# A change to a kernel

A Trainium2 kernel in raw Bass. Each change is traced through the code before it is run; then its result is given, and at the end why.

## The inputs

From the reference program:

~~~python
D_MODEL = 2048
BATCH = 1
SEQ = 128
DEPTH = 1
DEC_BATCH = 1
DEC_SEQ = 512
PAST_LEN = 128
GRID_W = 64
N_HEADS = 12
HEAD_DIM = 128
D_ATTN = N_HEADS * HEAD_DIM
D_SSM = 512
SSM_GROUP = 16
N_GROUPS = D_SSM // SSM_GROUP
STATE_DIM = 64
D_MIX = D_ATTN + D_SSM
D_IN = 3 * D_ATTN + D_SSM
WIN_H = 8
WIN_W = 16
Q_COL_BLOCK = 16
K_COL_BLOCK = 32
N_COL_BLOCKS = GRID_W // Q_COL_BLOCK
CTX_Q_BLOCK = 128
N_EXPERTS = 16
EXPERT_FF = 1024
CAPACITY_FACTOR = 2
EPS = 1e-6
NEG_INF = -1e30
kernel_name = "hymba_natten_s5_ec_diffusion_step"
~~~

The reference program's inputs, by name, type and shape:

~~~text
x_prompt: float32 [1, 128, 2048]
x_sample: float32 [1, 512, 2048]
cache_k: float32 [1, 1, 128, 12, 128]
cache_v: float32 [1, 1, 128, 12, 128]
state_ssm_re: float32 [1, 1, 2, 32, 64]
state_ssm_im: float32 [1, 1, 2, 32, 64]
c: float32 [1, 2048]
c_ctx: float32 [2048]
w_ada: float32 [1, 2048, 12288]
b_ada: float32 [1, 12288]
norm1_g: float32 [1, 2048]
norm2_g: float32 [1, 2048]
w_in: float32 [1, 2048, 5120]
q_norm_g: float32 [1, 128]
k_norm_g: float32 [1, 128]
rel_pos_bias: float32 [1, 12, 15, 31]
ssm_a_re: float32 [1, 2, 32, 64]
ssm_a_im: float32 [1, 2, 32, 64]
ssm_log_dt: float32 [1, 2, 32]
ssm_b_re: float32 [1, 2, 32, 64, 16]
ssm_b_im: float32 [1, 2, 32, 64, 16]
ssm_c_re: float32 [1, 2, 32, 16, 64]
ssm_c_im: float32 [1, 2, 32, 16, 64]
ssm_d: float32 [1, 512]
w_glu: float32 [1, 512, 512]
b_glu: float32 [1, 512]
w_out: float32 [1, 2048, 2048]
w_router: float32 [1, 2048, 16]
w_expert_gate: float32 [1, 16, 2048, 1024]
w_expert_up: float32 [1, 16, 2048, 1024]
w_expert_down: float32 [1, 16, 1024, 2048]
~~~

## The kernel

This version passes the check below. Parts that the changes do not touch are left out, as marked.

~~~python
from contextlib import ExitStack, contextmanager
import math
import numpy as np
import concourse.bass as bass
from concourse import mybir
F32 = mybir.dt.float32
U32 = mybir.dt.uint32
ALU = mybir.AluOpType
ACT = mybir.ActivationFunctionType
AX = mybir.AxisListType.X
P = 128
D = 2048
KT = D // P
N_CTX = 128
N_LAT = 512
TOK = N_CTX + N_LAT
TT = TOK // P
GRID_W = 64
ROWS = N_LAT // GRID_W
HEADS = 12
HD = 128
D_ATTN = HEADS * HD
D_SSM = 512
STATE = 64
SSM_C = 16
MIX_T = (D_ATTN + D_SSM) // P
EXPERTS = 16
FF = 1024
CAP_L = 2 * N_LAT // EXPERTS
CAP_C = 2 * N_CTX // EXPERTS
SLOTS = CAP_L + CAP_C
EPS = 1e-6
NEG = -1e30
RPB_W = 31
RPB_H = 15
SPAN = 7 * RPB_W + 32 + 16
RPB_PAD = 16
BANK = 512
ADA_RING = 4
ADA_PIECES = 16
KEY_START = [0, 64, 192, 256]
VARIANT = [0, 1, 1, 2]
# ... lines 43 to 49 stand in the diff
LATE_ALL = 16 * 16
LATE_SUMS = {3: 0, 6: 1, 8: 2, 11: 3}
HALF_T = TOK // 2
# ... lines 53 to 58 stand in the diff
    def mark(self, ins):
        ins.then_inc(self.sem, 1)
        self.k += 1
    def wait(self):
        self.eng.wait_ge(self.sem, self.base + self.k)
    def link(self, ins):
        self.mark(ins)
        self.wait()
# ... lines 67 to 74 left out
def trunk_step(nc, t, out):
    ctx = ExitStack()
    with ctx:
# ... lines 78 to 80 left out
        def sem(name):
            return ctx.enter_context(nc.semaphore(name))
        def free_sem(name, start=START):
# ... lines 84 to 86 left out
        def apart(eng):
            eng.sem_inc(s_steps, 1)
# ... lines 89 to 95 stand in the diff
        consts = sb("consts", [P, 352])
        ident, ones = consts[:, 0:128], consts[:, 128:256]
        masks = consts[:, 256:352].rearrange("p (v k) -> p v k", v=3)
        hT_ = sb("hT_", [P, KT * TOK])
        hT = hT_[:, :].rearrange("p (k t) -> p k t", k=KT)
        mixT_ = sb("mixT_", [P, (MIX_T + 1) * TOK])
# ... lines 102 to 113 left out
        scale1 = sb("scale1", [P, 32])
        shift1 = sb("shift1", [P, 32])
        small = sb("small", [P, 64])
        sel = sb("sel", [P, 2])
        work = sb("work", [P, 31240])
# ... lines 119 to 121 left out
        def take(n, parts=P):
            a = used[0]
            used[0] += n
            assert used[0] <= 31240, used[0]
            return work[0:parts, a:a + n]
# ... lines 127 to 152 left out
        BT = take(2048).rearrange("p (e n) -> p e n", e=16)
        W = take(16 * 144).rearrange("p (d i j c) -> p d i j c", d=2, i=8, j=9)
# ... lines 155 to 223 left out
        x1 = hT_[:, :].rearrange("p (t d) -> p t d", t=TT)
        at(late_end)
        gate1 = [take(1024).rearrange("p (c n) -> p c n", c=2)]
        channel_rows = take(BANK, 20)
# ... lines 228 to 233 left out
        top_v = take(SLOTS, 16)
        top_i = take(SLOTS, 16).bitcast(U32)
        top_a = take(2 * SLOTS, 16).bitcast(U32)
        top_f = take(SLOTS, 16)
# ... lines 238 to 240 left out
        gated = [take(512) for _ in range(2)]
# ... lines 242 to 257 stand in the diff
                          (diag[:, 48:64], 15, 16)]
        def router(c, k):
            if c == 0:
                return w_r[:, k, :]
            at_, first, _ = [s for s in context_router if s[1] <= k < s[2]][0]
            return at_[:, 16 * (k - first):16 * (k - first) + 16]
        BLOCKS = [(0, 0), (0, 1), (0, 2), (0, 3), (1, 0), (1, 1), (1, 2), (1, 3), (2, 0), (2, 1), (2, 2), (2, 3),
                  (3, 0), (3, 1), (3, 2), (3, 3), (4, 0), (4, 1), (4, 2), (4, 3)]
        junk = mixT_[:, HEADS * TOK:HEADS * TOK + BANK]
# ... lines 267 to 286 stand in the diff
        s_steps = sem("s_steps")
# ... lines 288 to 290 left out
        s_xa = sem("s_xa")
# ... lines 292 to 314 left out
        s_late_out = sem("s_late_out")
# ... lines 316 to 382 left out
        s_ex = sem("s_ex")
# ... lines 384 to 393 left out
        s_x1 = free_sem("s_x1")
        s_n2load = sem("s_n2load")
# ... lines 396 to 402 stand in the diff
        s_nmx = sem("s_nmx")
# ... lines 404 to 406 left out
        s_top = sem("s_top")
        s_topT = sem("s_topT")
# ... lines 409 to 419 stand in the diff
        s_ye = free_sem("s_ye")
# ... lines 421 to 423 left out
        s_logged, LOGGED = s_pT, 5 * HEADS
        s_partial, PARTIAL = s_pTev, 5 * HEADS
# ... lines 426 to 432 stand in the diff
        y_out, new_k, new_v, st_re, st_im = (out[n] for n in ("y", "new_k", "new_v", "st_re", "st_im"))
# ... lines 434 to 439 left out
        ORDER = [0, 1, 8, 2, 3, 9, 4, 5, 10, 6, 7, 11]
# ... lines 441 to 443 left out
        def used_up_to(r):
            return r + 1 if r < 8 else r - (r - 8) % 12 + USED[(r - 8) % 12] + 1
# ... lines 446 to 456 left out
        def late_source(m):
            col = 2 * D + m // 16 * BANK
            return w_ada_v[:, m % 16, col:col + BANK]
        def combined(h, n):
            return 5 * h + n
# ... lines 462 to 468 stand in the diff
            first = KEY_START[a]
            if first % P == 0:
                local = [(64, first // P, 0, P), (64 + P, first // P + 1, 0, P)]
# ... lines 472 to 477 left out
        def _(sp):
# ... lines 479 to 631 left out
            def piece(e, j, r):
                dst = w_ring[r % RING]
                if j < 8:
                    n = 4 // NEAR
                    src = (w_gate_v, w_up_v)[j % 2][:, bass.ds(e, 1), n * (j // 2):n * (j // 2) + n]
                    src = src.rearrange("p e b i n -> p (e b) (i n)")
                    dst = dst.rearrange("p (b n) -> p b n", b=n)
                else:
                    src = w_down_v[:, bass.ds(e, 1), j - 8, :].rearrange("p e n -> p (e n)")
                sp.dma_start(dst, src).then_inc(s_w[r % RING], 16)
# ... lines 642 to 645 left out
            sp.dma_start(x1, t["x"].rearrange("(t p) d -> p t d", p=P)).then_inc(s_xre, 16)
            for m in range(LATE_HEADS, LATE_HEADS + 4):
                late(m)
# ... lines 649 to 705 stand in the diff
        @block.scalar
        def _(act):
# ... lines 708 to 710 left out
            act.dma_start(prow[26:58, :], t["b_ada"][0, 0:2 * D].rearrange("(r n) -> r n", n=P)).then_inc(s_small, 16)
# ... lines 712 to 1037 left out
            def table(func):
# ... lines 1039 to 1046 stand in the diff
                if beside is not None:
                    evacuated(beside)
# ... lines 1049 to 1055 stand in the diff
                    act.wait_ge(s_logit, tt)
                act.activation(partial_logits, bank(7, P, tt * P) if tt < 4 else bank(1, P), ACT.Copy).then_inc(s_partial, 1)
            def exponential(tt):
# ... lines 1059 to 1161 stand in the diff
                return pe.transpose(dst, src, ident[0:parts, 0:parts])
# ... lines 1163 to 1165 left out
            turn(bank(7, 32, 64), crow, 32).then_inc(s_pt, 1)
# ... lines 1167 to 1580 left out
            for tt in range(TT):
                out_tile(0, tt, [k for k in range(8, MIX_T) if k != last_head])
                pe.wait_ge(s_o, 5 * last_head + tt + 1)
# ... lines 1584 to 1593 stand in the diff
                pe.matmul(bank(7, 32), ones, shift1[:, :], start=True, stop=True).then_inc(s_columns, 1)
            def turned_block(i):
                tt, n = BLOCKS[i]
                pe.wait_ge(s_x1, START + 5 * n + tt + 1)
# ... lines 1598 to 1600 left out
                    pe.wait_ge(s_lated, LATE_ALL)
# ... lines 1602 to 1608 stand in the diff
                pe.wait_ge(s_h2Tev, i + 1)
                if n == 0 and tt:
# ... lines 1611 to 1616 stand in the diff
                                     start=(n == 0 and tt in (0, 4)), stop=(n == 3), skip_group_check=True)
                last.then_inc(s_logged, 1)
            def logits(tt):
                pe.wait_ge(s_x1, START + 16)
                pe.wait_ge(s_partial, PARTIAL + tt + 1)
# ... lines 1622 to 1627 stand in the diff
                    pe.wait_ge(s_aff, tt + 1)
                    last = turn(bank(2, P, P * tt)[0:EXPERTS, :], aff[:, tt, :])
                last.then_inc(s_affT, 1)
            for n in range(1, 3):
                w_out_landed(2 * n)
                for tt in range(TT):
                    pe.wait_ge(s_x1, START + 5 * n + tt - 4)
# ... lines 1635 to 1660 left out
            for tt in range(1, 4):
                for s in range(5):
# ... lines 1663 to 1665 left out
                    if i:
# ... lines 1667 to 1672 stand in the diff
            logged_block(14)
            last_tile(4, range(3, 5))
# ... lines 1675 to 1680 stand in the diff
# ... lines 1681 to 1687 left out
# ... lines 1688 to 1719 stand in the diff
                    for f in range(8):
                        opens = k == 0 and (f == 0 or (f == 6 and u == 0))
                        for h in range(2):
                            last = pe.matmul(hidden_at(u, f)[64 * h:64 * h + 64, :],
# ... lines 1724 to 1732 stand in the diff
                        pe.wait_ge(s_ye, START + 6 * (e - 1) + 2 * c + 2)
                    for g, first, n, col in ((0, 0, 32, c), (1, 32, 32, c), (2, 64, 16, c), (3, 32 * c, 32 if c < 2 else 16, 3)):
                        last = pe.matmul(bank(3 + c)[32 * g:32 * g + n, :], actT[s][:, k, first:first + n],
# ... lines 1736 to 1772 stand in the diff
                for g, first, n, col in ((0, 0, 32, c), (1, 32, 32, c), (2, 64, 16, c), (3, 32 * c, 32 if c < 2 else 16, 3)):
                    last = pe.matmul(dst[32 * g:32 * g + n, :], actT[1][:, k, first:first + n],
                                     w[:, k % 2, col * BANK:(col + 1) * BANK], start=(k == 0), stop=(k == 7))
                return last
# ... lines 1777 to 1786 stand in the diff
        @block.vector
        def _(dve):
            ch = Chain(dve, s_dve)
            TT_, TS_, STT = dve.tensor_tensor, dve.tensor_scalar, dve.scalar_tensor_tensor
# ... lines 1791 to 2032 left out
            def normed(h):
                dve.wait_ge(s_root, h + 1)
                dve.wait_ge(s_comb, combined(h, 5))
                if h:
                    dve.wait_ge(s_knT, h)
                ch.mark(dve.reciprocal(query_scale, query_rms))
                ch.link(dve.reciprocal(rstd, rstd))
                STT(kT, keys, k_gain, rstd, ALU.mult, ALU.mult).then_inc(s_kn, 1)
# ... lines 2041 to 2127 left out
            def gain(n, tt):
# ... lines 2129 to 2133 left out
                TT_(xs_, xs_, buf, ALU.add).then_inc(s_x1, 1)
            def rooted(tt):
                dve.wait_ge(s_ss2, START + 15 + tt + 1)
                dve.tensor_reduce(stat[:, tt, 0:1], ssq[:, tt, :], AX, ALU.add).then_inc(s_ssum, 1)
                dve.wait_ge(s_nroot, 2 + tt + 1)
                root = dve.reciprocal(stat[:, tt, 1:2], stat[:, tt, 5:6])
                root.then_inc(s_rstd, 1)
                dve.wait_ge(s_rstd, RSTD + tt + 1)
# ... lines 2142 to 2158 stand in the diff
                    last = dve.tensor_reduce(shift_sums[:, c, :], product, AX, ALU.add)
# ... lines 2160 to 2174 stand in the diff
            def soft(tt):
                dve.wait_ge(s_logit, tt + 1)
                ch.link(STT(aff[:, tt, :], bank(0, 16, 16 * tt), stat[:, tt, 1:2], bias_rows[:, 0 if tt < 4 else 1, :],
                            ALU.mult, ALU.add))
                dve.tensor_reduce(stat[:, tt, 2:3], aff[:, tt, :], AX, ALU.max, negate=True).then_inc(s_nmx, 1)
# ... lines 2180 to 2234 left out
            ch.link(dve.tensor_copy(affT[:, N_LAT:TOK], bank(3, P)[0:EXPERTS, :]))
            for k in range(CAP_C // 8):
# ... lines 2237 to 2266 stand in the diff
                dst = actT[s].rearrange("p k s -> p (k s)")
                dve.wait_ge(s_sg, 2 * e + 1)
                TT_(dst[:, 0:6 * SLOTS], bank(2, 6 * SLOTS), act_g[:, 0:6 * SLOTS], ALU.mult).then_inc(s_hh, 1)
                dve.wait_ge(s_sg, 2 * e + 2)
                TT_(dst[:, 6 * SLOTS:8 * SLOTS], bank(1, 2 * SLOTS, 2 * SLOTS), act_g[:, 6 * SLOTS:8 * SLOTS], ALU.mult)\
                    .then_inc(s_hh, 1)
            def last_result(e, s):
                dve.wait_ge(s_added, START + e)
                for j in range(3):
# ... lines 2276 to 2279 left out
                    rows, cols = slice(32 * j, min(32 * j + 32, SLOTS)), slice(3 * BANK, 4 * BANK)
# ... lines 2281 to 2283 left out
            def result(e, s):
                dve.wait_ge(s_added, START + e)
# ... lines 2286 to 2304 stand in the diff
            ch = Chain(pool, s_pool)
# ... lines 2306 to 2424 left out
            for h in range(HEADS):
                bias(h)
                late(LATE_STEP * h, 8)
                if h + 1 < HEADS:
# ... lines 2429 to 2457 stand in the diff
                pool.wait_ge(s_scat, 16 * e)
                apart(pool)
                pool.sem_inc(s_added, 1)
                for half, done in enumerate((3, 6)):
                    pool.wait_ge(s_ye, START + 6 * e + done)
                    apart(pool)
                    pool.indirect_dma_start(y_out.rearrange("t (h d) -> (t h) d", h=2),
# ... lines 2465 to 2490 stand in the diff
def kernel(**inputs):
# ... lines 2492 to 2498 left out
    first = [_np.maximum(q - 8, 0), q, _np.minimum(q + 8, 16)]
# ... lines 2500 to 2532 left out
~~~

## The check

Each version is built for the chip and then run in the instruction-level simulator with its race detector on. The run must end, and the outputs must be finite and agree with the reference within bounds. A version can fail by a data race, a semaphore race, a deadlock, NaN or inf, wrong values, a read of memory that it has not written, or a refusal by the build. The simulator fills memory that was never written with NaN and refuses most reads of bytes that still belong to an earlier tile. The race detector takes semaphore waits and drains, with what follows from them, as order. Queue order serves between TensorE's matmuls and transposes, except in the row-tile case below; on another engine it does not order a compute instruction's write after an earlier compute instruction's read, whatever the distance. It also counts as data races, when nothing orders them, two engines on one PSUM bank and 32-partition quadrant, reads included; two matmuls from different row tiles of one tiling mode into one bank and quadrant; and two Pool instructions in which different Q7 cores both read or both write the same 16 partitions, the cores being counted from each operand's start partition. A wait on an engine's compute instruction covers its earlier compute instructions. Most reads of SBUF or PSUM bytes last written under another tensor's name are refused, padding included.

## Change 1, to the kernel above

~~~diff
--- before.py
+++ after.py
@@ -43,7 +43,7 @@
 SSM_FIRST, SSM_EACH = 4, 6
 BIAS_OFF = [16, 8, 0]
 START = 12
-RING_SLOTS = 8
+RING_SLOTS = 7
 LATE_PAIRS = 8
 LATE_STEP = 12
 LATE_HEADS = LATE_STEP * HEADS
@@ -53,6 +53,9 @@
 RAW = 5
 PRODUCTS = 7
 NEAR = 4
+BATCH = 8
+BY_VECTOR, BY_SCALAR, BY_POOL = range(0, 40), range(40, CAP_L), range(CAP_L, SLOTS)
+INDEX_BOUND = "the table's entries are masked to the range of the columns"
 class Chain:
     def __init__(self, eng, sem):
         self.eng, self.sem, self.base, self.k = eng, sem, 0, 0
@@ -89,7 +92,6 @@
         mod_d = nc.dram_tensor("mod_rows", (2, 6 * D), F32, kind="Internal").ap()
         u_d = nc.dram_tensor("u_rows", (TOK, D_SSM), F32, kind="Internal").ap()
         k_d = nc.dram_tensor("k_lags", (4, SSM_C, 8, 240), F32, kind="Internal").ap()
-        h2_d = nc.dram_tensor("h2_rows", (TOK, D), F32, kind="Internal").ap()
         PS = ctx.enter_context(nc.psum_tensor("PS", [P, 8 * BANK], F32))
         def bank(b, n=BANK, at=0):
             return PS[:, b * BANK + at:b * BANK + at + n]
@@ -242,16 +244,18 @@
         w_r = take(256).rearrange("p (k e) -> p k e", k=KT)
         aff = take(TT * 16).rearrange("p (t e) -> p t e", t=TT)
         stat = take(40).rearrange("p (t n) -> p t n", t=TT)
-        h2 = [work[:, i * D:(i + 1) * D] for i in range(2)]
+        tokens_lat = work[:, 0:KT * N_LAT].rearrange("p (k t) -> p k t", k=KT)
+        tokens_ctx = hT_[:, 0:KT * N_CTX].rearrange("p (k t) -> p k t", k=KT)
+        def tokens_of(tt, ks):
+            return tokens_lat[:, ks, tt * P:(tt + 1) * P] if tt < 4 else tokens_ctx[:, ks, :]
         def x1T(i):
-            b = i % 4
-            first = 4 * b if b < 3 else HEADS + 1
-            return mixT_[:, first * TOK:(first + 4) * TOK].rearrange("p (k t) -> p k t", k=4)[:, :, 0:P]
+            tt, n = BLOCKS[i]
+            return tokens_of(tt, slice(4 * n, 4 * n + 4))
         last_block = HEADS * TOK + BANK
         partial_logits = mixT_[:, last_block:last_block + P]
-        column_rows = mixT_[0:5 * KT, last_block:last_block + P]
+        rstd_rows = [mixT_[:, TOK * b:TOK * b + P] for b in (10, 11, 13, 14, 15)]
         bias_rows, fold = diag[:, 0:32].rearrange("p (c e) -> p c e", c=2), diag[:, 32:48]
-        scale_cols, shift_sums = [x[:, :].rearrange("p (c k) -> p c k", c=2) for x in (scale1, shift1)]
+        shift_sums = shift1[:, :].rearrange("p (c k) -> p c k", c=2)
         scale_ch, shift_ch = [x.rearrange("p (c k) -> p c k", c=2) for x in (small[:, 0:32], small[:, 32:64])]
         router_rest = work[:, 31240 - 32:31240]
         context_router = [(consts[:, 256:352], 0, 6), (fin[:, :], 6, 10), (router_rest, 10, 12), (pcol[:, 0:48], 12, 15),
@@ -267,20 +271,17 @@
         ssq = take(TT * 4).rearrange("p (t n) -> p t n", t=TT)
         slot_gate = take(16, SLOTS)
         slot_row = take(16, SLOTS).bitcast(U32)
-        row_from = [take(1, CAP_L).bitcast(U32) for _ in range(2)]
-        ctx_row = take(16, CAP_C).bitcast(U32)
-        ctx_from = [take(1, CAP_C).bitcast(U32) for _ in range(2)]
         row_to = [take(1, SLOTS).bitcast(U32) for _ in range(2)]
         half_row = [take(1, SLOTS).bitcast(U32) for _ in range(2)]
         assert used[0] <= 31240 - 32
         RING = RING_SLOTS
-        w_ring = [work[:, i * 4096:(i + 1) * 4096] for i in (5, 1, 2, 4, 3, 6)] + [hT_[:, 6144:6144 + 4096], work[:, 0:4096]]
-        gate2 = mixT_[0:SLOTS, 0:D]
-        xs = [mixT_[:, D * (1 + i):D * (2 + i)] for i in range(2)]
-        y_e = [mixT_[0:SLOTS, D * (3 + i):D * (4 + i)] for i in range(2)]
-        xsT = [hT_[:, i * 1280:(i + 1) * 1280].rearrange("p (k s) -> p k s", k=KT) for i in range(2)]
-        act_g = hT_[:, 2560:2560 + 8 * SLOTS]
-        actT = [hT_[:, 3200 + i * 640:3840 + i * 640].rearrange("p (k s) -> p k s", k=8) for i in range(2)]
+        w_ring = [work[:, i * 4096:(i + 1) * 4096] for i in (5, 3, 6, 2, 4)] + [mixT_[:, 0:4096], hT_[:, 6144:6144 + 4096]]
+        gate2 = mixT_[0:SLOTS, 4096:4096 + D]
+        y_e = [mixT_[0:SLOTS, 6144 + D * i:6144 + D * (i + 1)] for i in range(2)]
+        xsT = [hT_[:, 2048 + i * 1280:2048 + (i + 1) * 1280].rearrange("p (k s) -> p k s", k=KT) for i in range(2)]
+        act_g = hT_[:, 4608:4608 + 8 * SLOTS]
+        actT = [x.rearrange("p (k s) -> p k s", k=8) for x in (hT_[:, 5248:5888], mixT_[:, 10240:10880])]
+        top_rows = top_a[:, 0:SLOTS]
         s_xsum = sem("s_xsum")
         s_ssum = sem("s_ssum")
         s_nroot = sem("s_nroot")
@@ -396,7 +397,9 @@
         s_ss2 = free_sem("s_ss2")
         s_xsevd = sem("s_xsevd")
         s_x1out = sem("s_x1out")
-        s_h2out = [sem(f"s_h2out{i}") for i in range(2)]
+        s_x1first, FIRST_OUT = s_xa, 16
+        s_spread = sem("s_spread")
+        s_spreadev = sem("s_spreadev")
         s_h2T = sem("s_h2T")
         s_h2Tev = sem("s_h2Tev")
         s_logit = sem("s_logit")
@@ -409,11 +412,12 @@
         s_slot = sem("s_slot")
         s_gate2 = sem("s_gate2")
         s_w = [sem(f"s_w{i}") for i in range(RING)]
-        s_row = sem("s_row")
         s_row_to = sem("s_row_to")
-        s_gath = [sem(f"s_gath{i}") for i in range(2)]
-        s_xsT = sem("s_xsT")
-        s_xsev = sem("s_xsev")
+        s_normed = sem("s_normed")
+        s_tokens = sem("s_tokens")
+        s_byvector = sem("s_byvector")
+        s_byscalar = sem("s_byscalar")
+        s_bypool = sem("s_bypool")
         s_used = free_sem("s_used")
         s_sg = sem("s_sg")
         s_hh = free_sem("s_hh")
@@ -426,7 +430,6 @@
         s_rstd, RSTD = s_kn, HEADS
         s_router, ROUTER = s_mx, 5 * HEADS
         s_columns, COLUMNS = s_pv, 5 * HEADS
-        s_scaled, SCALED = s_ex, 5 * HEADS
         s_ctxout, CTXOUT = s_kvout[0], 16 * (HEADS // 2)
         s_dve = sem("s_dve")
         s_pool = sem("s_pool")
@@ -462,7 +465,21 @@
         def pieces_done(h, n):
             return PRODUCTS * h + n
         def done_gate_up(e):
-            return 8 if isinstance(e, int) and e == 0 else 12 * e + 7
+            return 8 if e == 0 else 12 * e + 7
+        def piece_of(r):
+            if r < 8:
+                return 0, r
+            if r >= 12 * EXPERTS - 4:
+                return EXPERTS - 1, r - 12 * EXPERTS + 12
+            e, j = (r - 8) // 12 + 1, ORDER[(r - 8) % 12]
+            return (e if j < 8 else e - 1), j
+        def token_at(slot_, v):
+            return (tokens_lat if slot_ < CAP_L else tokens_ctx)[:, :, bass.ds(v, 1)]
+        def rows_loaded(engine, e, first):
+            _, rows = nc.values_load_multi_w_load_instructions(
+                top_rows[e:e + 1, first:first + BATCH], engines=[engine], min_val=0,
+                max_val=(N_LAT if first < CAP_L else N_CTX) - 1, skip_runtime_bounds_check_because=INDEX_BOUND)
+            return rows
         def windows(a):
             if a == 4:
                 return [(64, TT - 1, 0, P)]
@@ -649,57 +666,39 @@
             late_bias(4)
             sp.wait_ge(s_biasm, HEADS)
             w_out(2)
-            piece(0, 4, 4)
+            piece(0, 1, 1)
             sp.wait_ge(s_pv, 5 * HEADS)
             sp.wait_ge(s_o, 5 * HEADS)
             for x in range(2):
                 sp.wait_ge(s_kvout[x], 16 * (HEADS // 2))
             gates(0)
             gates(1)
-            piece(0, 5, 5)
+            piece(0, 2, 2)
             w_out(3)
             w_out(4)
             gates(2)
             w_out(5)
             sp.wait_ge(s_late_out, 192)
-            sp.dma_start(w_r, t["w_router"].rearrange("(k p) e -> p k e", p=P)).then_inc(s_n2load, 16)
+            sp.dma_start(w_r.rearrange("p (b i) e -> p b (i e)", i=NEAR),
+                         t["w_router"].rearrange("(b p i) e -> p b (i e)", p=P, i=NEAR)).then_inc(s_n2load, 16)
             for x, src in enumerate((t["norm2"], mod_d[1:2, 4 * D:5 * D], mod_d[0:1, 4 * D:5 * D],
                                      mod_d[1:2, 3 * D:4 * D], mod_d[0:1, 3 * D:4 * D])):
-                sp.dma_start(column_rows[KT * x:KT * x + KT, :], src.rearrange("o (k p) -> (o k) p", p=P)).then_inc(s_n2load, 16)
                 sp.dma_start(channel_rows[4 * x:4 * x + 4, :], src.rearrange("o (b m) -> (o b) m", b=4)).then_inc(s_n2load, 16)
             w_out(6)
             gates(3)
             w_out(7)
             sp.wait_ge(s_omm, START + 15)
             piece(0, 0, 0)
-            sp.wait_ge(s_x1, START + 15)
-            sp.wait_ge(s_columns, COLUMNS + 1)
-            sp.wait_ge(s_late_out, 256)
-            piece(0, 1, 1)
             sp.wait_ge(s_omm, START + 20)
-            piece(0, 2, 2)
-            piece(0, 3, 3)
-            sp.wait_ge(s_gath[0], 32)
-            sp.wait_ge(s_x1out, 16 * (TT - 1))
+            for r in range(3, 6):
+                piece(0, r, r)
+            sp.wait_ge(s_x1out, 16 * (TT - 2))
             sp.wait_ge(s_ctxout, CTXOUT + 16)
             sp.wait_ge(s_h2T, len(BLOCKS))
             piece(0, 6, 6)
-            for s in range(2):
-                sp.wait_ge(s_h2out[s], 16 * (3 - s))
-            piece(0, 7, 7)
-            def next_piece(e, j, r, before):
-                sp.wait_ge(s_used, START + before + used_up_to(r - RING))
-                apart(sp)
-                piece(e, j, r)
-            for q, j in enumerate(ORDER):
-                next_piece(1 if j < 8 else 0, j, 8 + q, 0)
-            with sp.Fori(0, EXPERTS // 2 - 1) as i:
-                for s in range(2):
-                    for q, j in enumerate(ORDER):
-                        next_piece(2 * i + 2 + s - j // 8, j, 20 + 12 * s + q, 24 * i)
-            last = 24 * (EXPERTS // 2 - 1)
-            for j in range(8, 12):
-                next_piece(EXPERTS - 1, j, 12 + j, last)
+            for r in range(RING, 12 * EXPERTS):
+                sp.wait_ge(s_used, START + used_up_to(r - RING))
+                piece(*piece_of(r), r)
             sp.wait_ge(s_vout, 16 * HEADS // 2)
             sp.wait_ge(s_finout, 32)
             sp.wait_ge(s_scat, 16 * EXPERTS + 16)
@@ -1039,8 +1038,10 @@
                 act.activation(stat[:, 0, 6:7], eps[:, :], func)
             def evacuated(i):
                 act.wait_ge(s_h2T, i + 1)
-                if i >= 4:
-                    act.wait_ge(s_logged, LOGGED + i - 3)
+                if i == 0:
+                    act.wait_ge(s_late_out, 256)
+                elif BLOCKS[i] == (4, 0):
+                    act.wait_ge(s_x1first, FIRST_OUT + 16)
                 act.activation(x1T(i), bank(5 + i % 2).rearrange("p (k t) -> p k t", k=4), ACT.Copy).then_inc(s_h2Tev, 1)
             def rooted(tt, beside=None):
                 square(3, tt)
@@ -1049,7 +1050,7 @@
                 act.wait_ge(s_ssum, tt + 1)
                 act.activation(stat[:, tt, 5:6], stat[:, tt, 0:1], ACT.Sqrt, bias=eps[:, :], scale=1 / D).then_inc(s_nroot, 1)
             def x1_out(tt):
-                act.dma_start(y_out[tt * P:(tt + 1) * P, :], x1[:, tt, :]).then_inc(s_x1out, 16)
+                act.dma_start(y_out[tt * P:(tt + 1) * P, :], x1[:, tt, :]).then_inc(s_x1out if tt else s_x1first, 16)
             def partial(tt):
                 act.wait_ge(s_logged, LOGGED + BLOCKS.index((tt, 3)) + 1)
                 if tt:
@@ -1059,103 +1060,94 @@
                 act.wait_ge(s_nmx, tt + 1)
                 act.activation(aff[:, tt, :], aff[:, tt, :], ACT.Exp, bias=stat[:, tt, 2:3],
                                accum_out=stat[:, tt, 3:4]).then_inc(s_eaff, 1)
-            def scaled(tt, blocks=range(4)):
-                act.wait_ge(s_rstd, RSTD + tt + 1)
-                if tt >= 2:
-                    act.wait_ge(s_h2out[tt % 2], 16 * (tt // 2))
-                for b in blocks:
-                    cols = slice(b * BANK, (b + 1) * BANK)
-                    act.activation(h2[tt % 2][:, cols].rearrange("t (i p) -> t i p", i=NEAR),
-                                   x1[:, tt, cols].rearrange("t (p i) -> t i p", i=NEAR), ACT.Identity,
-                                   scale=stat[:, tt, 1:2]).then_inc(s_scaled, 1)
-            def h2_out(tt):
-                act.wait_ge(s_scaled, SCALED + 4 * (tt + 1))
-                act.dma_start(h2_d[tt * P:(tt + 1) * P, :], h2[tt % 2]).then_inc(s_h2out[tt % 2], 16)
+            def spread_out(tt):
+                act.wait_ge(s_spread, tt + 1)
+                act.activation(rstd_rows[tt], bank(1 if tt < 3 else 3, P), ACT.Copy).then_inc(s_spreadev, 1)
+            def modulated(tt, ks=range(KT)):
+                act.wait_ge(s_normed, tt + 1)
+                c = 0 if tt < 4 else 1
+                for k in ks:
+                    last = act.activation(tokens_of(tt, k), tokens_of(tt, k), ACT.Identity, scale=scale_ch[:, c, k:k + 1],
+                                          bias=shift_ch[:, c, k:k + 1])
+                if KT - 1 in ks:
+                    last.then_inc(s_tokens, 1)
+            near_ks, far_ks = range(0, 8), range(8, KT)
             rooted(0)
             x1_out(0)
             evacuated(0)
-            scaled(0)
             evacuated(1)
             evacuated(2)
             evacuated(3)
-            h2_out(0)
             evacuated(4)
             partial(0)
             rooted(1)
             x1_out(1)
             evacuated(5)
-            scaled(1)
             evacuated(6)
+            spread_out(0)
             exponential(0)
             evacuated(7)
-            h2_out(1)
             evacuated(8)
             partial(1)
             evacuated(9)
             rooted(2)
             x1_out(2)
+            modulated(0, near_ks)
             evacuated(10)
+            spread_out(1)
             exponential(1)
-            scaled(2)
+            modulated(0, far_ks)
             evacuated(11)
             evacuated(12)
             partial(2)
             evacuated(13)
+            spread_out(2)
             exponential(2)
+            modulated(1, near_ks)
             evacuated(14)
             table(ACT.Sqrt)
             rooted(3, 15)
             table(ACT.Exp)
-            h2_out(2)
             partial(3)
+            spread_out(3)
             exponential(3)
             evacuated(16)
             x1_out(3)
-            scaled(3)
+            modulated(1, far_ks)
             evacuated(17)
             table(ACT.Sqrt)
             evacuated(18)
-            h2_out(3)
             rooted(4, 19)
-            scaled(4, range(0, 2))
+            partial(4)
+            act.dma_start(y_out[N_LAT:TOK, :], x1[:, 4, :]).then_inc(s_ctxout, 16)
+            spread_out(4)
             table(ACT.Exp)
-            partial(4)
-            scaled(4, range(2, 4))
-            h2_out(4)
+            modulated(2)
             exponential(4)
-            act.dma_start(y_out[N_LAT:TOK, :], x1[:, 4, :]).then_inc(s_ctxout, 16)
-            act.wait_ge(s_h2out[0], 48)
-            act.wait_ge(s_h2out[1], 32)
-            act.wait_ge(s_logit, TT)
-            def tokens_out(e, s, blocks):
-                for b in blocks:
-                    act.wait_ge(s_xsT, 4 * e + b + 1)
-                    rows = bank(6 + b % 2).rearrange("p (k r) -> p k r", k=4)
-                    for k in range(4 * b, 4 * b + 4):
-                        act.activation(xsT[s][:, k, 0:CAP_L], rows[:, k % 4, 0:P:2], ACT.Identity,
-                                       scale=scale_ch[:, 0, k:k + 1], bias=shift_ch[:, 0, k:k + 1])
-                        last = act.activation(xsT[s][:, k, CAP_L:SLOTS], rows[:, k % 4, 1:P:8], ACT.Identity,
-                                              scale=scale_ch[:, 1, k:k + 1], bias=shift_ch[:, 1, k:k + 1])
-                    last.then_inc(s_xsev, 1)
+            modulated(3)
+            modulated(4)
+            def gathered(e):
+                s = e % 2
+                for first in range(BY_SCALAR.start, BY_SCALAR.stop, BATCH):
+                    for i, v in enumerate(rows_loaded(mybir.EngineType.Activation, e, first)):
+                        last = act.activation(xsT[s][:, :, first + i:first + i + 1], token_at(first + i, v), ACT.Copy)
+                last.then_inc(s_byscalar, 1)
             def hidden(e):
                 act.wait_ge(s_used, START + done_gate_up(e))
                 act.wait_ge(s_hh, START + 2 * e)
                 act.activation(act_g[:, 0:6 * SLOTS], bank(0, 6 * SLOTS), ACT.Silu).then_inc(s_sg, 1)
                 act.activation(act_g[:, 6 * SLOTS:8 * SLOTS], bank(1, 2 * SLOTS), ACT.Silu).then_inc(s_sg, 1)
-            act.wait_ge(s_x1out, 16 * (TT - 1))
-            tokens_out(0, 0, (0, 2))
-            act.wait_ge(s_late_out, 256)
+            act.wait_ge(s_x1out, 16 * (TT - 2))
+            act.wait_ge(s_top, 1)
+            act.wait_ge(s_tokens, TT)
+            gathered(0)
             act.dma_start(gate2[0:CAP_L, :], mod_d[1:2, 5 * D:6 * D].to_broadcast([CAP_L, D])).then_inc(s_gate2, 16)
             act.dma_start(gate2[CAP_L:SLOTS, :], mod_d[0:1, 5 * D:6 * D].to_broadcast([CAP_C, D])).then_inc(s_gate2, 16)
-            tokens_out(1, 1, range(3))
-            hidden(0)
-            tokens_out(1, 1, range(3, 4))
-            with act.Fori(0, EXPERTS // 2 - 1) as i:
-                for s in range(2):
-                    tokens_out(2 * i + 2 + s, s, range(3))
-                    hidden(2 * i + 1 + s)
-                    tokens_out(2 * i + 2 + s, s, range(3, 4))
-            hidden(EXPERTS - 1)
+            gathered(1)
+            for e in range(EXPERTS):
+                hidden(e)
+                if e + 2 < EXPERTS:
+                    gathered(e + 2)
         @block.tensor
         def _(pe):
             def turn(dst, src, parts=P):
@@ -1584,10 +1576,9 @@
                 last = out_tile(0, tt, [last_head])
                 last.then_inc(s_omm, 1)
             def columns_turned():
-                pe.wait_ge(s_n2load, 176)
-                turn(bank(5, 5 * KT), column_rows, 5 * KT)
+                pe.wait_ge(s_n2load, 96)
                 for i in range(NEAR):
-                    last = turn(bank(5, 20, 5 * KT + 20 * i), channel_rows[:, i:BANK:NEAR], 20)
+                    last = turn(bank(5, 20, 20 * i), channel_rows[:, i:BANK:NEAR], 20)
                 last.then_inc(s_columns, 1)
             def shifts_summed():
                 pe.wait_ge(s_router, ROUTER + 1)
@@ -1602,7 +1593,7 @@
                 if i >= 2:
                     pe.wait_ge(s_h2Tev, i - 1)
                 for j in range(4):
-                    last = turn(bank(5 + i % 2, P, j * P), x1[:, tt, n * BANK + j * P:n * BANK + (j + 1) * P])
+                    last = turn(bank(5 + i % 2, P, j * P), x1[:, tt, n * BANK + j:(n + 1) * BANK:NEAR])
                 last.then_inc(s_h2T, 1)
             def logged_block(i):
                 tt, n = BLOCKS[i]
@@ -1611,6 +1602,7 @@
                     pe.wait_ge(s_partial, PARTIAL + (tt if tt < 4 else 2))
                 if (tt, n) == (4, 0):
                     pe.wait_ge(s_x1, START + 17)
+                    pe.wait_ge(s_spreadev, 3)
                 for j in range(4):
                     dst = bank(7, P, tt * P) if tt < 4 else bank(1, P)
                     last = pe.matmul(dst[32 * j:32 * j + 16, :], router(0 if tt < 4 else 1, 4 * n + j), x1T(i)[:, j, :],
@@ -1622,6 +1614,13 @@
                 if tt:
                     pe.wait_ge(s_nmx, tt)
                 pe.matmul(bank(0, 16, 16 * tt), partial_logits, fold, start=True, stop=True).then_inc(s_logit, 1)
+            def spread(tt):
+                pe.wait_ge(s_rstd, RSTD + tt + 1)
+                pe.wait_ge(s_x1, START + 17 if tt < 3 else START + 19)
+                if tt:
+                    pe.wait_ge(s_spreadev, tt)
+                pe.matmul(bank(1 if tt < 3 else 3, P), stat[:, tt, 1:2].to_broadcast([P, P]), ident, start=True, stop=True)\
+                    .then_inc(s_spread, 1)
             def latents_turned():
                 pe.wait_ge(s_x1, START + 18)
                 for tt in range(4):
@@ -1667,6 +1666,7 @@
                         logged_block(i - 1)
                     if (tt, s) in ((2, 1), (3, 0), (3, 3)):
                         logits({(2, 1): 0, (3, 0): 1, (3, 3): 2}[tt, s])
+                        spread({(2, 1): 0, (3, 0): 1, (3, 3): 2}[tt, s])
                 last_tile(tt, range(15, 16))
             last_tile(4, range(0, 3))
             turned_block(15)
@@ -1675,6 +1675,7 @@
             logged_block(15)
             last_tile(4, range(5, 7))
             logits(3)
+            spread(3)
             turned_block(16)
             last_tile(4, range(7, 8))
             latents_turned()
@@ -1688,32 +1689,26 @@
             logged_block(18)
             turned_block(19)
             logged_block(19)
+            spread(4)
             logits(4)
             pe.wait_ge(s_x1, START + 19)
             pe.wait_ge(s_aff, TT)
+            pe.wait_ge(s_spreadev, TT)
             turn(bank(3, P)[0:EXPERTS, :], aff[:, 4, :]).then_inc(s_affT, 1)
-            pe.wait_ge(s_top, 1)
-            turn(bank(2, 16)[0:SLOTS, :], top_v, 16)
-            turn(bank(2, 16, 16)[0:SLOTS, :], top_f, 16).then_inc(s_topT, 1)
-            def tokens_turned(e, b):
-                return 4 * e + b - 1
-            def turn_four(e, s, b):
-                if e == 0:
-                    if b >= 2:
-                        pe.wait_ge((s_xsev, s_xsevd)[b % 2], 1)
-                elif e == 1 and b < 2:
-                    pe.wait_ge((s_xsev, s_xsevd)[b], 2)
-                else:
-                    pe.wait_ge(s_xsev, tokens_turned(e, b) - 2)
-                for k in range(4 * b, 4 * b + 4):
-                    last = turn(bank(6 + b % 2, P, (k - 4 * b) * P), xs[s][:, k * P:(k + 1) * P])
-                last.then_inc(s_xsT, 1)
+            pe.wait_ge(s_top, 2)
+            turn(bank(6, 16)[0:SLOTS, :], top_v, 16)
+            turn(bank(6, 16, 16)[0:SLOTS, :], top_f, 16).then_inc(s_topT, 1)
+            def tokens_in(e):
+                pe.wait_ge(s_byvector, e + 1)
+                pe.wait_ge(s_byscalar, e + 1)
+                if e < 2:
+                    pe.wait_ge(s_bypool, e + 1)
             def hidden_at(u, f):
                 return bank(2 * u, SLOTS, f * SLOTS) if f < 6 else bank(1, SLOTS, (2 * u + f - 6) * SLOTS)
-            def landed(r, rounds):
-                pe.wait_ge(s_w[r % RING], 16 * (rounds + r // RING + 1))
-            def gate_up(s, j, r, rounds):
-                landed(r, rounds)
+            def landed(r):
+                pe.wait_ge(s_w[r % RING], 16 * (r // RING + 1))
+            def gate_up(s, j, r):
+                landed(r)
                 u = j % 2
                 w = w_ring[r % RING].rearrange("p (k b m i) -> p k b i m", k=4, b=4, i=2)
                 for k in range(4 * (j // 2), 4 * (j // 2) + 4):
@@ -1724,9 +1719,9 @@
                                              w[:, k % 4, f // 2, f % 2, 64 * h:64 * h + 64], xsT[s][:, k, :],
                                              start=opens, stop=(k == KT - 1), skip_group_check=True)
                 last.then_inc(s_used, 1)
-            def down(e, s, k, r, rounds):
+            def down(e, s, k, r):
                 if k % 2 == 0:
-                    landed(r, rounds)
+                    landed(r)
                 w = w_ring[r % RING].rearrange("p (k n) -> p k n", k=2)
                 for c in range(3):
                     if k == 0:
@@ -1736,37 +1731,19 @@
                                          w[:, k % 2, col * BANK:(col + 1) * BANK], start=(k == 0), stop=(k == 7))
                 if k % 2 == 1:
                     last.then_inc(s_used, 1)
-            def expert(e, s, r0, rounds, tokens):
+            def expert(e, s, r0):
                 pe.wait_ge(s_hh, START + 2 * e)
+                tokens_in(e)
                 for j in range(9):
-                    if j < 8 and j % 2 == 0:
-                        pe.wait_ge(s_xsev, tokens_turned(e, j // 2))
                     if j < 8:
-                        gate_up(s, j, r0 + ORDER.index(j), rounds)
+                        gate_up(s, j, r0 + ORDER.index(j))
                     if j:
-                        down(e - 1, 1 - s, j - 1, r0 + ORDER.index(8 + (j - 1) // 2), rounds)
-                    if tokens is not None and j % 2 == 1:
-                        if j == 1:
-                            pe.wait_ge(s_gath[1 - s], tokens)
-                        turn_four(e + 1, 1 - s, j // 2)
-            pe.wait_ge(s_gath[0], 32)
-            turn_four(0, 0, 0)
-            turn_four(0, 0, 1)
+                        down(e - 1, 1 - s, j - 1, r0 + ORDER.index(8 + (j - 1) // 2))
+            tokens_in(0)
             for j in range(8):
-                if j % 2 == 0:
-                    pe.wait_ge((s_xsev, s_xsevd)[j // 2 % 2], j // 4 + 1)
-                gate_up(0, j, j, 0)
-                if j in (0, 2):
-                    turn_four(0, 0, 2 + j // 2)
-                if j in (3, 5):
-                    if j == 3:
-                        pe.wait_ge(s_gath[1], 32)
-                    turn_four(1, 1, j // 2 - 1)
-                elif j == 7:
-                    turn_four(1, 1, 2)
-                    turn_four(1, 1, 3)
+                gate_up(0, j, j)
             for e in range(1, EXPERTS):
-                expert(e, e % 2, 12 * e - 4, 0, 32 * ((e + 1) // 2 + 1) if e + 1 < EXPERTS else None)
+                expert(e, e % 2, 12 * e - 4)
             def last_down(k, c):
                 dst = last_bank(c)
                 w = w_ring[(12 * EXPERTS - 4 + k // 2) % RING].rearrange("p (k n) -> p k n", k=2)
@@ -1777,10 +1754,10 @@
             pe.wait_ge(s_hh, START + 2 * EXPERTS)
             for k in range(6):
                 if k % 2 == 0:
-                    landed(12 * EXPERTS - 4 + k // 2, 0)
+                    landed(12 * EXPERTS - 4 + k // 2)
                 for c in range(3):
                     last_down(k, c)
-            landed(12 * EXPERTS - 1, 0)
+            landed(12 * EXPERTS - 1)
             for c in range(3):
                 last_down(6, c)
                 last_down(7, c).then_inc(s_used, 1)
@@ -2142,17 +2119,18 @@
             def by_near(table, c):
                 return table[:, c, :].rearrange("p (b i) -> p b i", i=NEAR)
             def columns():
-                cols = bank(5, 5 * KT).rearrange("p (x k) -> p x k", x=5)
-                channels = bank(5, 5 * KT, 5 * KT).rearrange("p (i x b) -> p x b i", i=NEAR, x=5)
+                channels = bank(5, 5 * KT).rearrange("p (i x b) -> p x b i", i=NEAR, x=5)
                 dve.wait_ge(s_columns, COLUMNS + 1)
                 dve.wait_ge(s_x1, START + 5 * 2 + 2)
                 for c in range(2):
-                    product = gated[1][:, 256 * c:256 * c + 256].rearrange("p (k e) -> p k e", k=KT)
-                    ch.mark(TT_(product, w_r, cols[:, 3 + c, :].unsqueeze(2).to_broadcast([P, KT, 16]), ALU.mult))
-                    ch.mark(dve.tensor_copy(scale_cols[:, c, :], cols[:, 1 + c, :]))
                     ch.mark(dve.tensor_copy(by_near(scale_ch, c), channels[:, 1 + c]))
                     ch.mark(dve.tensor_copy(by_near(shift_ch, c), channels[:, 3 + c]))
                 ch.mark(dve.tensor_reduce(fold, ident.rearrange("p (q e) -> p e q", q=4)[:, 0:16, :], AX, ALU.add))
+                ch.wait()
+                for c in range(2):
+                    product = gated[1][:, 256 * c:256 * c + 256].rearrange("p (k e) -> p k e", k=KT)
+                    ch.mark(TT_(product, w_r, shift_ch[:, c, :].unsqueeze(2).to_broadcast([P, KT, 16]), ALU.mult))
+                    ch.mark(STT(by_near(scale_ch, c), by_near(scale_ch, c), 1.0, channels[:, 0], ALU.add, ALU.mult))
                 ch.wait()
                 for c in range(2):
                     product = gated[1][:, 256 * c:256 * c + 256].rearrange("p (k e) -> p e k", k=KT)
@@ -2160,15 +2138,11 @@
                     if c == 0:
                         ch.mark(last)
                 last.then_inc(s_router, 1)
-                for c in range(2):
-                    ch.mark(STT(scale_cols[:, c, :], scale_cols[:, c, :], 1.0, cols[:, 0, :], ALU.add, ALU.mult))
-                    ch.mark(STT(by_near(scale_ch, c), by_near(scale_ch, c), 1.0, channels[:, 0], ALU.add, ALU.mult))
-                ch.wait()
                 for at_, first, end in context_router:
                     ch.mark(TT_(at_.rearrange("p (k e) -> p k e", e=16), w_r[:, first:end, :],
-                                scale_cols[:, 1, first:end].unsqueeze(2).to_broadcast([P, end - first, 16]), ALU.mult))
+                                scale_ch[:, 1, first:end].unsqueeze(2).to_broadcast([P, end - first, 16]), ALU.mult))
                 ch.wait()
-                ch.link(TT_(w_r, w_r, scale_cols[:, 0, :].unsqueeze(2).to_broadcast([P, KT, 16]), ALU.mult))
+                ch.link(TT_(w_r, w_r, scale_ch[:, 0, :].unsqueeze(2).to_broadcast([P, KT, 16]), ALU.mult))
             def shifts():
                 dve.wait_ge(s_columns, COLUMNS + 2)
                 dve.tensor_copy(bias_rows, bank(7, 32).rearrange("p (c e) -> p c e", c=2)).then_inc(s_router, 1)
@@ -2237,30 +2211,32 @@
                 best(affT[:, N_LAT:TOK], slice(CAP_L + 8 * k, CAP_L + 8 * k + 8))
             lo, hi = top_a[:, 0:CAP_L], top_a[:, SLOTS:SLOTS + CAP_L]
             ch.mark(TS_(lo, top_i[:, 0:CAP_L], GRID_W - 1, 3, ALU.bitwise_and, ALU.logical_shift_left))
-            ch.mark(TS_(hi, top_i[:, 0:CAP_L], 6, None, ALU.logical_shift_right))
+            ch.mark(TS_(hi, top_i[:, 0:CAP_L], 6, ROWS - 1, ALU.logical_shift_right, ALU.bitwise_and))
+            ch.mark(TS_(top_a[:, CAP_L:SLOTS], top_i[:, CAP_L:SLOTS], N_CTX - 1, None, ALU.bitwise_and))
             ch.link(dve.tensor_copy(top_f[:, CAP_L:SLOTS], top_i[:, CAP_L:SLOTS]))
             ch.mark(TS_(top_f[:, CAP_L:SLOTS], top_f[:, CAP_L:SLOTS], float(N_LAT), None, ALU.add))
-            ch.link(TT_(lo, lo, hi, ALU.bitwise_or))
+            TT_(lo, lo, hi, ALU.bitwise_or).then_inc(s_top, 1)
+            dve.wait_ge(s_top, 1)
             dve.tensor_copy(top_f[:, 0:CAP_L], lo).then_inc(s_top, 1)
+            ch.wait()
+            def gathered(e, slots):
+                s = e % 2
+                for first in range(slots.start, slots.stop, BATCH):
+                    for i, v in enumerate(rows_loaded(mybir.EngineType.DVE, e, first)):
+                        last = dve.tensor_copy(xsT[s][:, :, first + i:first + i + 1], token_at(first + i, v))
+                return last
+            dve.wait_ge(s_x1out, 16 * (TT - 2))
+            dve.wait_ge(s_tokens, TT)
+            gathered(0, BY_VECTOR).then_inc(s_byvector, 1)
             dve.wait_ge(s_topT, 1)
-            ch.mark(dve.tensor_copy(slot_gate, bank(2, 16)[0:SLOTS, :]))
-            ch.link(dve.tensor_copy(ctx_row, bank(2, 16, 16)[CAP_L:SLOTS, :]))
-            dve.tensor_copy(slot_row, bank(2, 16, 16)[0:SLOTS, :]).then_inc(s_slot, 1)
+            ch.mark(dve.tensor_copy(slot_gate, bank(6, 16)[0:SLOTS, :]))
+            dve.tensor_copy(slot_row, bank(6, 16, 16)[0:SLOTS, :]).then_inc(s_slot, 1)
             ch.wait()
             dve.wait_ge(s_slot, 1)
             for half in range(2):
                 ch.mark(TS_(half_row[half], slot_row[:, EXPERTS - 1:EXPERTS], 1, half, ALU.logical_shift_left, ALU.bitwise_or))
             ch.wait()
-            dve.wait_ge(s_x1out, 16 * (TT - 1))
-            for b in (1, 3):
-                dve.wait_ge(s_xsT, b + 1)
-                rows = bank(7).rearrange("p (k r) -> p k r", k=4)
-                for k in range(4 * b, 4 * b + 4):
-                    TS_(xsT[0][:, k, 0:CAP_L], rows[:, k % 4, 0:P:2], scale_ch[:, 0, k:k + 1], shift_ch[:, 0, k:k + 1],
-                        ALU.mult, ALU.add)
-                    last = TS_(xsT[0][:, k, CAP_L:SLOTS], rows[:, k % 4, 1:P:8], scale_ch[:, 1, k:k + 1], shift_ch[:, 1, k:k + 1],
-                               ALU.mult, ALU.add)
-                last.then_inc(s_xsevd, 1)
+            gathered(1, BY_VECTOR).then_inc(s_byvector, 1)
             dve.wait_ge(s_gate2, 32)
             def hidden(e, s):
                 dve.wait_ge(s_used, START + done_gate_up(e))
@@ -2286,19 +2262,22 @@
                 dve.wait_ge(s_used, START + 12 * e + 20)
                 for j in range(3):
                     cols = slice(j * BANK, (j + 1) * BANK)
-                    STT(y_e[s][:, cols], bank(3 + j)[0:SLOTS, :], slot_gate[:, bass.ds(e, 1)], gate2[:, cols],
+                    STT(y_e[s][:, cols], bank(3 + j)[0:SLOTS, :], slot_gate[:, e:e + 1], gate2[:, cols],
                         ALU.mult, ALU.mult).then_inc(s_ye, 1)
                     rows, cols = slice(32 * j, min(32 * j + 32, SLOTS)), slice(3 * BANK, 4 * BANK)
                     n = rows.stop - rows.start
-                    STT(y_e[s][rows, cols], bank(3 + j)[96:96 + n, :], slot_gate[rows, bass.ds(e, 1)], gate2[rows, cols],
+                    STT(y_e[s][rows, cols], bank(3 + j)[96:96 + n, :], slot_gate[rows, e:e + 1], gate2[rows, cols],
                         ALU.mult, ALU.mult).then_inc(s_ye, 1)
+            def gathered_later(e):
+                if e < EXPERTS:
+                    gathered(e, BY_VECTOR)
+                    gathered(e, BY_POOL).then_inc(s_byvector, 1)
             hidden(0, 0)
-            with dve.Fori(0, EXPERTS // 2 - 1) as i:
-                for s in range(2):
-                    hidden(2 * i + 1 + s, 1 - s)
-                    result(2 * i + s, s)
-            hidden(EXPERTS - 1, 1)
-            result(EXPERTS - 2, 0)
+            gathered_later(2)
+            for e in range(1, EXPERTS):
+                hidden(e, e % 2)
+                result(e - 1, 1 - e % 2)
+                gathered_later(e + 2)
             last_result(EXPERTS - 1, 1)
         @block.gpsimd
         def _(pool):
@@ -2429,29 +2408,24 @@
                     near_weights(h + 1)
                 late(LATE_STEP * h + 8, 4)
             late(LATE_HEADS, LATE_ALL - LATE_HEADS)
-            def rows_of(e, rows=slot_row):
-                return rows[:, e:e + 1] if isinstance(e, int) else rows[:, bass.ds(e, 1)]
-            def gather(e, s):
-                if not isinstance(e, int) or e > 1:
-                    pool.wait_ge(s_xsT, 4 * e - 4)
-                    apart(pool)
-                pool.tensor_copy(row_from[s], rows_of(e)[0:CAP_L]).then_inc(s_row, 1)
-                pool.tensor_copy(ctx_from[s], rows_of(e, ctx_row)).then_inc(s_row, 1)
-                pool.wait_ge(s_row, 2 * e)
-                apart(pool)
-                for at_, rows in ((row_from[s], slice(0, P, 2)), (ctx_from[s], slice(1, P, 8))):
-                    pool.indirect_dma_start(xs[s][rows], None, h2_d,
-                                            bass.IndirectOffsetOnAxis(ap=at_, axis=0)).then_inc(s_gath[s], 16)
+            def normed(tt):
+                pool.wait_ge(s_spreadev, tt + 1)
+                pool.wait_ge(s_logged, LOGGED + BLOCKS.index((tt, 3)) + 1)
+                tile_ = tokens_of(tt, slice(0, KT))
+                TT_(tile_, tile_, rstd_rows[tt].unsqueeze(1).to_broadcast([P, KT, P]), ALU.mult).then_inc(s_normed, 1)
+            def gathered(e):
+                s = e % 2
+                for first in range(BY_POOL.start, BY_POOL.stop, BATCH):
+                    for i, v in enumerate(rows_loaded(mybir.EngineType.Pool, e, first)):
+                        last = pool.tensor_copy(xsT[s][:, :, first + i:first + i + 1], token_at(first + i, v))
+                last.then_inc(s_bypool, 1)
             def scatter(e, s):
-                if not isinstance(e, int) or e > 0:
+                if e:
                     pool.wait_ge(s_scat, 16 * e)
-                    apart(pool)
                 pool.sem_inc(s_added, 1)
-                pool.tensor_copy(row_to[s], rows_of(e)).then_inc(s_row_to, 1)
+                pool.tensor_copy(row_to[s], slot_row[:, e:e + 1]).then_inc(s_row_to, 1)
                 pool.wait_ge(s_row_to, e + 1)
-                apart(pool)
                 pool.wait_ge(s_ye, START + 6 * e + 6)
-                apart(pool)
                 pool.indirect_dma_start(y_out, bass.IndirectOffsetOnAxis(ap=row_to[s], axis=0), y_e[s], None,
                                         compute_op=ALU.add).then_inc(s_scat, 16)
             def last_scatter(e, s):
@@ -2465,26 +2439,16 @@
                                             bass.IndirectOffsetOnAxis(ap=half_row[half], axis=0),
                                             y_e[s][:, half * D // 2:(half + 1) * D // 2], None,
                                             compute_op=ALU.add).then_inc(s_scat, 16)
-            pool.wait_ge(s_logit, TT)
-            for s in range(2):
-                ch.link(pool.memset(xs[s], 0.0))
+            for tt in range(TT):
+                normed(tt)
+            pool.wait_ge(s_x1out, 16 * (TT - 2))
+            pool.wait_ge(s_top, 1)
+            pool.wait_ge(s_tokens, TT)
+            for e in range(2):
+                gathered(e)
             pool.wait_ge(s_slot, 1)
-            pool.wait_ge(s_h2out[1], 32)
-            pool.indirect_dma_start(xs[0][0:P:2], None, h2_d, bass.IndirectOffsetOnAxis(ap=slot_row[0:CAP_L, 0:1], axis=0))\
-                .then_inc(s_gath[0], 16)
-            pool.wait_ge(s_h2out[0], 48)
-            pool.indirect_dma_start(xs[0][1:P:8], None, h2_d, bass.IndirectOffsetOnAxis(ap=ctx_row[:, 0:1], axis=0))\
-                .then_inc(s_gath[0], 16)
-            gather(1, 1)
-            pool.wait_ge(s_x1out, 16 * (TT - 1))
             pool.wait_ge(s_ctxout, CTXOUT + 16)
-            gather(2, 0)
-            with pool.Fori(0, EXPERTS // 2 - 2) as i:
-                for s in range(2):
-                    gather(2 * i + 3 + s, 1 - s)
-                    scatter(2 * i + s, s)
-            gather(EXPERTS - 1, 1)
-            for e in range(EXPERTS - 4, EXPERTS - 1):
+            for e in range(EXPERTS - 1):
                 scatter(e, e % 2)
             last_scatter(EXPERTS - 1, 1)
             pool.wait_ge(s_scat, 16 * EXPERTS + 16)
~~~

### Trace

1. Hunks in order.
- `RING_SLOTS` goes 8 to 7. `BATCH`, the `BY_*` slot ranges (0-39, 40-63, 64-79) and `INDEX_BOUND` are new. `h2_d` is gone.
- `tokens_lat` is `work[:,0:8192]` and `tokens_ctx` is `hT_[:,0:2048]`. `x1T` becomes a view of them. `rstd_rows` lie in `mixT_` blocks 10, 11, 13, 14, 15.
- `w_ring`, `gate2`, `xsT`, `act_g` and `actT` move.
- Semaphores: `s_x1first` aliases `s_xa`; `s_spread`, `s_spreadev`, `s_normed`, `s_tokens`, `s_byvector`, `s_byscalar`, `s_bypool` are new; the gather semaphores go.
- SP: router load in near order, static piece loop. ACT: evacuation into tokens, `spread_out`, `modulated`, `gathered`.
- PE: strided turns, `spread`, simpler expert loop. DVE: `columns`, masks, `gathered`. Pool: `normed`, `gathered`, plain scatter.

2. Channel order. `turned_block` now takes `x1[:, tt, n * BANK + j:(n + 1) * BANK:NEAR]`, so partition p of k=4n+j is channel 512n+4p+j. The router load `(b p i) e -> p b (i e)` gives the same, and the old `h2` column shuffle fed the expert weights that order. `channel_rows[:, i:BANK:NEAR]`, unpacked through `(i x b)`, matches too. `s_n2load` collects 16+5·16 = 96, the value waited for.

3. `columns`. Does the product read the shift before its copy lands? `ch.wait()` follows the copies. `scale_ch` is finished by an STT with one PSUM input, then a wait, before `context_router` and `w_r` use it. The reduce of `gated[1]` is unmarked for c=1, but later waits on the Vector chain cover it.

4. Is `work[:,0:8192]` free at `evacuated(0)`? The lower half was `h2`, written after the first rstd. The upper half was old ring slot 1, loaded after `s_x1` START+15, one `s_columns` and `s_late_out` 256. ACT now has `rooted(0)` (x1 tile 15 gained, Vector past `columns`), `s_h2T` 1 (TensorE past `columns_turned`) and `s_late_out` 256. All conditions are present. The issuer of the last late DMA is left out.

5. `tokens_ctx` overwrites x1 tile 0. `evacuated(16)` is block (4,0) and waits `s_x1first` 32. That assumes `s_xa` ended at 16 earlier; its lines are left out. TensorE finished turning tile 0 at block 3. The other x1 tiles: `xsT` (2048-4608), `act_g` (4608-5248) and `actT[0]` (5248-5888) sit in tiles 1 and 2, and every writer waits for or follows `s_x1out` 48, which is the outputs of tiles 1-3. Piece 6 at 6144 waits also for `CTXOUT` and all 20 turns.

6. `mixT_` has 17·640 = 10880 columns: ring 0-4096, `gate2` to 6144, `y_e` to 10240, `actT[1]` to 10880. `rstd_rows` use the first 128 columns of their blocks. Does a still-running output tile read those? They are token tile 0 only, whose matmuls precede the spreads in TensorE order. `partial_logits` at 8192 and junk at 7680-8192 are in block 12, which is avoided. `y_e` is written by Vector only after `s_tokens` 5, hence after Pool read the rows.

7. Spread arithmetic: a broadcast stationary of rstd against `ident` gives out[m,n] = rstd[n], the needed row. Banks: `spread(0)` to bank 1 waits START+17, so tile (3,1) is evacuated; tiles 3 and 4 use bank 3 after START+19. `logged_block` (4,0) reuses bank 1 after `s_spreadev` 3, and the final affinity turn into bank 3 waits `s_spreadev` 5. ACT reads in between are ordered both ways.

8. Circular waits in this stretch? TensorE issues `spread(0)` after `logits(0)`, at block 6 if the hidden numbering runs five blocks per tile. ACT does `spread_out(0)` after `evacuated(6)`, and turn 7 needs only evacuation 5. `modulated(0)` needs `normed(0)`, which needs `s_spreadev` 1 and four logged blocks, all earlier. Last: `partial(4)`, `spread_out(4)`, `modulated(2)`, `exponential(4)` face `spread(4)` then `logits(4)`; none waits backwards. Pool normalises 0..4 in the order ACT asks.

9. In-place token edits. Pool's `normed(tt)` waits for the logged count through block (tt,3), so TensorE has read the raw tile. ACT's `modulated` waits `s_normed`; its `last.then_inc(s_tokens, 1)` fires once per tile, giving 5. `TT_` in the Pool block is bound in left-out lines. All Pool operands here start at partition 0, so cores keep to their own partitions.

10. Indices. Latent `lo` = (i&63)<<3 | (i>>6), below 512; context is masked to 127 and written to `top_a[:,64:80]`, which does not meet `hi` at 80. The OR increments `s_top` to 1 after both; the engine wait covers the earlier context write. TensorE needs `top_f` and waits 2. The old h2 rows had the same numbering, with context offset 512 kept only in `top_f`.
Is `top_a` alive to expert 15? The old ring filled 4096-28672 before selection finished, which argues that it lies outside; its exact offset is left out. Registers are loaded 8 at a time; the builder's limit is not stated.

11. `xsT` reuse. ACT `gathered(e+2)` follows `hidden(e)`, which waited `s_used` START+12e+7 (START+8 for e=0). For e=1: 8 from expert 0, eight gates plus downs 1, 3, 5 = 19, matching. Vector follows the same wait. `s_byvector` runs 1, 2, then one per `gathered_later`; expert e waits e+1. Pool columns count only for experts 0 and 1; afterwards Vector writes all of 64-79 before incrementing. Each slot is written once per expert.

12. Ring of 7. Piece 7 refills slot 0 after use 1, before gate 7 needs it. r=8 is expert 1 piece 0; r=187 is expert 15 piece 7 (`ORDER[11]`=11 gives e−1=14, j=11). r=188-191 are expert 15 downs 8-11. `landed` uses r//7+1, as the loads do. Initial pieces inherit the old guards for the same regions: 12288 after `s_biasm`, 24576 after `s_o`, 8192 and 16384 after `s_omm` START+20; piece 5 in `mixT_` has the last too.

13. PSUM before experts: top values go to bank 6, whose evacuation 19 was awaited by `logged_block(19)`. Banks 0-2 were read by Vector and ACT before `s_byvector` and `s_byscalar`. Scatter no longer waits for tile 0's output directly, but `s_tokens` 5 follows ACT's wait on `s_x1first`, so the accumulate into `y_out` is ordered. `row_to[s]` reuse is held by `s_scat` 16e. The removed `apart` calls leave every wait.

14. Forecast: no printed fault was met. The riskiest new access is context tokens over x1 tile 0, closed by `act.wait_ge(s_x1first, FIRST_OUT + 16)`. Residual doubt lies in register use, the `s_xa` count and hidden bindings. A pass is expected.

Verdict before the run: it passes the check (chance of passing: 77 in 100).

### Result

The version passed the check. It also gave the right result on a Trainium2 chip.

## Why change 1 passed

A near version failed with a data race:

~~~text
PsumBankConflict: PSUM bank conflict (core 0): PE WRITE(PS) and the earlier DVE READ(PS) both use PSUM bank 2, partitions 0-31, and nothing orders them: the earlier instruction is DVE instruction #1130 and engine PE is only synchronized with DVE instructions through #1128.
Prior Instruction I-23854 : DVE TensorCopy out=[dt.uint32@work_set+31132:[[31240, 80], [1, 16]]] in=[dt.float32@PS_set+1040:[[4096, 80], [1, 16]]]  update:S[s_slot]++1
[cut]
~~~

From that version to this one:

~~~diff
--- before.py
+++ after.py
@@ -1697,6 +1697,6 @@
             turn(bank(3, P)[0:EXPERTS, :], aff[:, 4, :]).then_inc(s_affT, 1)
             pe.wait_ge(s_top, 2)
-            turn(bank(2, 16)[0:SLOTS, :], top_v, 16)
-            turn(bank(2, 16, 16)[0:SLOTS, :], top_f, 16).then_inc(s_topT, 1)
+            turn(bank(6, 16)[0:SLOTS, :], top_v, 16)
+            turn(bank(6, 16, 16)[0:SLOTS, :], top_f, 16).then_inc(s_topT, 1)
             def tokens_in(e):
                 pe.wait_ge(s_byvector, e + 1)
@@ -2230,6 +2230,6 @@
             gathered(0, BY_VECTOR).then_inc(s_byvector, 1)
             dve.wait_ge(s_topT, 1)
-            ch.mark(dve.tensor_copy(slot_gate, bank(2, 16)[0:SLOTS, :]))
-            dve.tensor_copy(slot_row, bank(2, 16, 16)[0:SLOTS, :]).then_inc(s_slot, 1)
+            ch.mark(dve.tensor_copy(slot_gate, bank(6, 16)[0:SLOTS, :]))
+            dve.tensor_copy(slot_row, bank(6, 16, 16)[0:SLOTS, :]).then_inc(s_slot, 1)
             ch.wait()
             dve.wait_ge(s_slot, 1)
~~~

The easiest place to break is the move of the top values to slots, which this change puts beside the first expert. TensorE enters expert 0 on `pe.wait_ge(s_byvector, e + 1)`, so 1. Vector gives that increment at `gathered(0, BY_VECTOR).then_inc(s_byvector, 1)`, before it waits for `s_topT` and copies the slots out of PSUM. Nothing then orders those copies before the first gate matmuls.

In the near version the copies read bank 2, and `hidden_at(1, f)` is `bank(2, ...)` for f below 6. The message names the read: PS_set+1040 is 2·512+16, `slot_row`, #1130. TensorE knows Vector only through #1128, likely the last gathering copy. The exact TensorE write is cut from the message; likely it is up piece j=1 of expert 0, the first to write bank 2.

Here both use bank 6. Expert matmuls, those of `last_down` apart, write banks 0-2 and 3-5. Before the turn, `logged_block(19)` waits `s_h2Tev` 20, so bank 6 is evacuated. Afterwards `tokens_in(1)` waits `s_byvector` 2, which follows the copies; `last_bank` is left out, but its matmuls come later still.

The rule, two engines on one bank and quadrant need an order, is in the message and the Trainium skill's PSUM page. The near version on a chip: not run.

The trace in hindsight. The forecast was right. Step 13 came nearest: it showed bank 6 free before the turn and banks 0-2 read before the expert, but never asked whether Vector's slot copies, issued after `s_byvector` 1, meet expert 0's matmuls. Step 14 named the context tokens over x1 tile 0 as the riskiest access instead.

Step 12 is false in "r=187 is expert 15 piece 7": (187−8)%12 = 11, so it is expert 14, piece 11, as its own bracket computes.

Steps 4, 5, 9 and 10 rested partly on left-out lines (late DMA issuer, earlier `s_xa` count, `TT_` in Pool, `top_a` offset), and step 8 on guessed block numbering. The passing run settles those doubts and the register doubt for the simulator; the chip run gave the right result.

To carry over. When a change lets TensorE start on a semaphore given before another engine's PSUM reads, check which banks those later reads use against the banks the matmuls write next.
